# A change to a kernel

A Trainium2 kernel in Tile for eight cores. Each change is traced through the code before it is run; then its result is given, and at the end why.

## The inputs

From the reference program:

~~~python
D_MODEL = 1024
BATCH = 1
SEQ = 512
DEPTH = 2
ATT_HEADS = 8
ATT_HEAD_DIM = 64
ATT_ROPE_DIM = ATT_HEAD_DIM // 4
ATT_ROPE_THETA = 500000.0
DILATED_GROUPS = ((128, 1), (512, 4), (2048, 16))
RET_HEADS = 8
RET_QK_DIM = 64
RET_V_DIM = 2 * RET_QK_DIM
RET_THETA = 10000.0
RET_CHUNK = 128
D_FF = 4 * D_MODEL
PLE_DIM = 256
NORM_EPS = 1e-6
GN_EPS = 1e-5
MASK_VALUE = -1e30
ATT_W = ATT_HEADS * ATT_HEAD_DIM
RET_QK_W = RET_HEADS * RET_QK_DIM
RET_V_W = RET_HEADS * RET_V_DIM
IN_SPLITS = (ATT_W, ATT_W, ATT_W, RET_QK_W, RET_QK_W, RET_V_W, RET_V_W, D_MODEL, D_MODEL)
IN_WIDTH = sum(IN_SPLITS)
kernel_name = "hybrid_dilated_attn_retention_block"
_drawn_inputs = setup_float32
def setup_float32(seed: int = 0) -> dict:
    key = jax.random.key(0)
    ks = jax.random.split(key, 16)
    def dense(k, shape, fan_in):
        return jax.random.normal(k, shape, jnp.float32) * (fan_in ** -0.5)
    def gain(k):
        return 1.0 + 0.05 * jax.random.normal(k, (DEPTH, D_MODEL), jnp.float32)
    expo = 5.0 + jnp.arange(RET_HEADS, dtype=jnp.float32)
    base_logit = jnp.log(jnp.exp2(expo) - 1.0)
    ret_decay_logit = base_logit[None, None, :] + 0.1 * jax.random.normal(ks[10], (DEPTH, 2, RET_HEADS), jnp.float32)
    return {
        "x": jax.random.normal(ks[0], (BATCH, SEQ, D_MODEL), jnp.float32),
        "p": jax.random.normal(ks[1], (DEPTH, BATCH, SEQ, PLE_DIM), jnp.float32),
        "w_in": dense(ks[2], (DEPTH, D_MODEL, IN_WIDTH), D_MODEL),
        "w_att_out": dense(ks[3], (DEPTH, ATT_W, D_MODEL), ATT_W),
        "w_ret_out": dense(ks[4], (DEPTH, RET_V_W, D_MODEL), RET_V_W),
        "w_out": dense(ks[5], (DEPTH, D_MODEL, D_MODEL), D_MODEL),
        "w_mlp_up": dense(ks[6], (DEPTH, D_MODEL, D_FF), D_MODEL),
        "w_mlp_down": dense(ks[7], (DEPTH, D_FF, D_MODEL), D_FF),
        "w_ple_gate": dense(ks[8], (DEPTH, D_MODEL, D_MODEL), D_MODEL),
        "w_ple_proj": dense(ks[9], (DEPTH, PLE_DIM, D_MODEL), PLE_DIM),
        "ret_decay_logit": ret_decay_logit,
        "norm_mix_pre": gain(ks[11]),
        "norm_mix_post": gain(ks[12]),
        "norm_mlp_pre": gain(ks[13]),
        "norm_mlp_post": gain(ks[14]),
        "norm_ple": gain(ks[15]),
    }
def setup_float32(seed=0):
    import zlib
    import numpy as np
    out = dict(_drawn_inputs(seed))
    spreads = {}
    factors = {}
    for name, (base, spread) in spreads.items():
        noise = np.random.default_rng([zlib.crc32(name.encode()), seed]).standard_normal(out[name].shape)
        drawn = base * np.exp(spread * noise) if base else spread * noise
        out[name] = __import__('jax').numpy.asarray(drawn.astype(out[name].dtype))
    for name, factor in factors.items():
        out[name] = (out[name] * factor).astype(out[name].dtype)
    return out
def setup_inputs():
    return {k: jnp.asarray(v).astype(jnp.bfloat16) for k, v in setup_float32(0).items()}
~~~

## The kernel

This version passes the check below. Parts that the changes do not touch are left out, as marked.

~~~python
import numpy as np
import ml_dtypes
from concourse import mybir
import concourse.bass as bass
AF = mybir.ActivationFunctionType
ALU = mybir.AluOpType
BF = mybir.dt.bfloat16
F32 = mybir.dt.float32
AX = ("core_a", "core_b", "hbm")
NEPS, GEPS = 1e-6, 1e-5
L, S, D = 2, 512, 1024
def input_shard_spec():
    return {
        "x": (None, AX, None),
        "p": (None, None, AX, None),
        "w_mlp_up": (None, None, AX),
        "w_mlp_down": (None, AX, None),
        "ret_decay_logit": (None, None, AX),
    }
def _tables():
    pos = np.arange(S).reshape(8, 2, 32).transpose(1, 0, 2).reshape(-1).astype(np.float64)
    cosA = np.ones((128, S))
# ... lines 23 to 45 left out
    code = np.array([255, 0, 53, 84])[m]
# ... lines 47 to 50 left out
    bf = np.concatenate([np.eye(128), perm, sel.reshape(128, 64), np.tile(np.eye(32), (4, 4)) / D, cosA * sc_q, sinA * sc_q, cosA * sc_k, sinA * sc_k], 1)
    return bf.astype(ml_dtypes.bfloat16), code.astype(np.uint8)
def kernel(tc, ins, outs):
    nc = tc.nc
    G = [list(range(8))]
    V, A, T, PO = nc.vector, nc.scalar, nc.tensor, nc.gpsimd
# ... lines 57 to 62 left out
    with ExitStack() as es:
        cp = es.enter_context(tc.sbuf_pool(name="consts", bufs=1))
        wp = es.enter_context(tc.sbuf_pool(name="w", bufs=1))
# ... lines 66 to 70 left out
        ET = mybir.EngineType
        es.enter_context(tc.manual_schedule(engines={ET.PE, ET.Activation, ET.DVE, ET.SP, ET.Pool}))
        def load(o, i, eng=None):
            (eng or nc.sync).dma_start(out=o, in_=i)
        GR = range(2)
        xh = wp.tile([128, 512], BF, name="xh", tag="xh")
        for hf in range(2):
            load(xh[hf * 64:hf * 64 + 64, :], ins["x"][0, :, hf * 512:hf * 512 + 512], (nc.sync, A)[hf])
        cb = cp.tile([128, 2496], BF, name="cb")
        load(cb[:, 0:448], dbf[:, 0:448], A)
        pre = cp.tile([128, 2], F32, name="pre")
        V.memset(pre[:], 0.0)
        A.activation(out=pre[:], in_=pre[:], func=AF.Exp)
        lnm = cp.tile([128, 3, 384], F32, name="lnm")
# ... lines 85 to 87 left out
        nhalf = cp.tile([128, 4], F32, name="nhalf")
        V.memset(nhalf[:], -0.5)
        itab = cp.tile([128, 128], F32, name="itab")
        PO.iota(itab[:], pattern=[[1, 128]], base=128, channel_multiplier=-1, allow_small_or_imprecise_dtypes=True)
        dl = cp.tile([128, 4], BF, name="dl")
        load(dl[:], ins["ret_decay_logit"].rearrange("a b c -> (a b c)").unsqueeze(0).to_broadcast([128, 4]), PO)
        load(cb[:, 448:2496], dbf[:, 448:2496], PO)
        dtab = cp.tile([128, 800], F32, name="dtab")
        for q in range(4):
            PO.iota(dtab[32 * q:32 * q + 32], pattern=[[1, 800]], base=-288 - 64 * q, channel_multiplier=-1, allow_small_or_imprecise_dtypes=True)
        wz = cp.tile([128, 384], BF, name="wz")
        V.memset(wz[:], 0.0)
        m2 = cp.tile([128, 128], F32, name="m2")
        m4 = cp.tile([128, 128], F32, name="m4")
        mt = cp.tile([128, 128], F32, name="mt")
        def add_diag(o, a, b):
            V.tensor_scalar(out=mt[:], in0=itab[:], scalar1=o, scalar2=1.0 / D, op0=ALU.is_equal, op1=ALU.mult)
            V.tensor_tensor(out=a[:], in0=b[:], in1=mt[:], op=ALU.add)
        V.tensor_scalar(out=m2[:], in0=itab[:], scalar1=128.0, scalar2=1.0 / D, op0=ALU.is_equal, op1=ALU.mult)
        add_diag(64.0, m2, m2)
        add_diag(192.0, m2, m2)
        gate_t = cp.tile([1, 32], BF, name="gate_t")
        misc = pk.tile([128, 512], F32, name="misc")
        cnt = {"gate": 0, "stat": 0}
        def gate(t):
            i = cnt["gate"]
            cnt["gate"] += 1
            load(gate_t[0:1, i:i + 1], t)
        def warm(n):
            for _ in range(n):
                T.matmul(misc[:, 128:512], lhsT=wz[:, 0:128], rhs=wz[:], start=True, stop=True)
        gains = {}
        def load_gain(l, nm):
            t = wp.tile([128, 256], BF, name=f"g_{nm}", tag=f"g_{nm}")
            load(t[:], ins[nm][l].rearrange("(q n) -> q n", q=4).unsqueeze(1).to_broadcast([4, 32, 256]))
            gains[nm] = t
        W = {}
        WIN = ((0, 64, 0), (1536, 64, 64), (512, 64, 128), (2048, 64, 192), (1024, 64, 640), (2560, 128, 704),
               (3584, 128, 256), (4608, 256, 384))
        def win_tile():
            return wp.tile([128, 8, 832], BF, name="win", tag="win")
        def load_win(w, l, lo, hi):
            src = ins["w_in"][l]
            for base, wd, dst in WIN[lo:hi]:
                load(w[:, :, dst:dst + wd], src[:, bass.ds(pid * wd + base, wd)].rearrange("(k p) n -> p k n", p=128))
        def load_big(l, key, nm, kt, n, ch, order=None, new=True):
            if new:
                W[key] = wp.tile([128, kt, n], BF, name=key, tag={"wout": "wsq", "wgate": "wsq"}.get(key, key))
            w = W[key]
            src = ins[nm][l].rearrange("(k p) n -> p k n", p=128)
            for k in (order or range(0, kt, ch)):
                load(w[:, k:k + ch, :], src[:, k:k + ch, :])
        gh = wp.tile([128, 512], BF, name="gh", tag="gh")
# ... lines 141 to 144 left out
        def full():
            return pf.tile([128, 512], F32, name="mm", tag="mm")
        def half():
            return full()[:, 0:256]
        def means(s, n=1, m=None):
            i = cnt["stat"] % 32
            cnt["stat"] += 1
            ps = misc[:, 4 * i:4 * i + n]
            parts = s if isinstance(s, list) else [s]
            for k, x in enumerate(parts):
                T.matmul(ps, lhsT=(m or m4)[:], rhs=x, start=k == 0, stop=k == len(parts) - 1)
            return ps
        def small(nm, n=1):
            return sp.tile([128, n], F32, name=nm, tag=nm, bufs=4)
        def sq_sum(src, acc=None, scale=1.0):
            n = src.shape[-1]
            junk = sp.tile([128, 256], BF, name="junk", tag="junk", bufs=2)
            if acc is None:
                acc = small("ss")[:]
            A.activation(out=junk[:, 0:n], in_=src, func=AF.Square, scale=scale, accum_out=acc)
            return acc
        def powr(x, n=1):
            r = small("pw", 4)
            PO.tensor_tensor(out=r[:, 0:n], in0=x, in1=nhalf[:, 0:n], op=ALU.pow)
            return r
        def plus_eps(ps, n=1):
            x = small("rx", 2)
            V.tensor_scalar(out=x[:, 0:n], in0=ps, scalar1=NEPS, scalar2=None, op0=ALU.add)
            return x[:, 0:n]
        KO = (0, 2, 4, 6, 1, 3, 5, 7)
        JS = (slice(0, 128), slice(128, 256))
        def transpose_u(u, uT, j, eng):
            tp = pt.tile([128, 4, 32], BF, name="tp", tag="tp")
            T.transpose(tp[:].rearrange("p q r -> p (q r)"), u[:, JS[j]], ident)
            if eng is A:
                A.copy(out=uT[:, j], in_=tp[:])
            else:
                V.tensor_copy(out=uT[:, j], in_=tp[:])
        def utiles():
            return sp.tile([128, 256], BF, name="u", tag="u", bufs=4), sp.tile([128, 2, 4, 32], BF, name="uT", tag="uT", bufs=4)
        def views(uT):
            return [uT[:, j, q] for j in range(2) for q in range(4)]
        def gather2(srcs, dsts):
            with tc.collective(replica_groups=G, shared_outs=[d[:] for d in dsts], sems=len(dsts)) as cc:
                incs = []
                for s, t, d in zip(cc.sems, srcs, dsts):
                    incs.append(cc.remote_dma_broadcast_einops(d[:], t, remote_sem=s, repeat="R p f -> S p R f"))
                for s, d, i in zip(cc.sems, dsts, incs):
                    cc.wait_inc(s, i, acquire=[d[:]])
        class Exchange:
            def __init__(self, dsts):
                self.cm = tc.collective(replica_groups=G, shared_outs=[d[:] for d in dsts], sems=len(dsts))
                self.cc = self.cm.__enter__()
                self.i = 0
            def send(self, dst, src, **pattern):
                s = self.cc.sems[self.i]
                self.i += 1
                inc = self.cc.remote_dma_broadcast_einops(dst, src, remote_sem=s, **pattern)
                self.cc.wait_inc(s, inc, acquire=[dst])
            def close(self):
                self.cm.__exit__(None, None, None)
        def ua_tiles(g):
            return [ap.tile([128, 8, 128], BF, name=f"ua{g}{j}", tag=f"ua{g}{j}", bufs=2) for j in range(2)]
        def gather_u(X, uT, uas):
            for j in range(2):
                X.send(uas[j][:], uT[:, j].rearrange("p q r -> p (q r)"), repeat="R p f -> S p R f")
            return [u[:, :, 32 * q:32 * q + 32] for u in uas for q in range(4)]
        def row_mm(ps, lts, w, kks, order):
            for kk in kks:
                for q in range(4):
                    T.matmul(ps[32 * q:32 * q + 32, 0:256], lhsT=lts[kk], rhs=w[:, order[kk], 256 * q:256 * q + 256],
                             start=kk == 0, stop=kk == 7, tile_position=(0, 32 * q))
        def scaled_u(h, r, gain):
            u, uT = utiles()
            for j in range(2):
                V.scalar_tensor_tensor(out=u[:, JS[j]], in0=h[:, JS[j]], scalar=r, in1=gain[:, JS[j]], op0=ALU.mult, op1=ALU.mult)
            return u, uT
        warm(9)
        ssx = small("ss")
        xj = sp.tile([128, 512], BF, name="xj", tag="pe")
        A.activation(out=xj[:], in_=xh[:], func=AF.Square, accum_out=ssx[:])
        lg = cp.tile([128, 4], F32, name="lg")
        t0 = cp.tile([128, 4], F32, name="lg0")
        t1 = cp.tile([128, 4], F32, name="lg1")
        V.tensor_copy(out=lg[:], in_=dl[:])
        V.tensor_scalar(out=t0[:], in0=lg[:], scalar1=0.0, scalar2=None, op0=ALU.min)
        V.scalar_tensor_tensor(out=t1[:], in0=t0[:], scalar=2.0, in1=lg[:], op0=ALU.mult, op1=ALU.subtract)
        A.activation(out=t1[:], in_=t1[:], func=AF.Exp)
        xas = [ap.tile([128, 8, 128], BF, name=f"xa{i}", tag=("part00", "part01", "part10", "part11")[i]) for i in range(4)]
        X = Exchange(xas)
        rx = powr(plus_eps(means(ssx[:], 1, m2)))
        warm(3)
        K0 = (0, 4, 1, 5, 2, 6, 3, 7)
        xu = sp.tile([128, 512], BF, name="xu", tag="pe")
        xT = [ap.tile([128, 2, 64], BF, name=f"xT{i}", tag=("qT", "kT", "va", "vr")[i]) for i in range(4)]
        for a, b in ((0, 128), (128, 256), (256, 512)):
            V.scalar_tensor_tensor(out=xu[:, a:b], in0=xh[:, a:b], scalar=rx[:, 0:1], in1=gh[:, a:b], op0=ALU.mult, op1=ALU.mult)
        for i in range(4):
            tp = pt.tile([128, 2, 64], BF, name="tp", tag="tp")
            T.transpose(tp[:].rearrange("p h r -> p (h r)"), xu[:, i * 128:i * 128 + 128], ident)
            if i % 2:
                V.tensor_copy(out=xT[i][:], in_=tp[:])
            else:
                A.copy(out=xT[i][:], in_=tp[:])
        for i in range(4):
            X.send(xas[i][:], xT[i][:].rearrange("p k r -> p (k r)"), repeat="R p f -> S p R f")
        X.close()
        xvs = [x[:, :, 64 * j:64 * j + 64] for x in xas for j in range(2)]
        ua = [[x[:, :, 32 * g:32 * g + 32] for x in xvs] for g in GR]
        V.tensor_scalar(out=t1[:], in0=t1[:], scalar1=1.0, scalar2=None, op0=ALU.add)
        A.activation(out=t1[:], in_=t1[:], func=AF.Ln)
        gate(xT[3][0:1, 1, 0:1])
        code = sp.tile([128, 1152], mybir.dt.uint8, name="code", tag="sm")
        load(code[:], dff[:, :])
        load_win(win, 0, 4, 6)
        load_win(win, 0, 6, 7)
        load_win(win, 0, 7, 8)
        xb = [sp.tile([128, 256], BF, name=f"xb{g}", tag="u", bufs=4) for g in GR]
        for g in GR:
            load(xb[g][:], ins["x"][0, 32 * g:32 * g + 32].rearrange("r (q n) -> q r n", q=4))
        V.tensor_tensor(out=lg[:], in0=t0[:], in1=t1[:], op=ALU.subtract)
        nlg = cp.tile([128, 4], F32, name="nlg")
        V.tensor_scalar(out=nlg[:], in0=lg[:], scalar1=-1.0, scalar2=None, op0=ALU.mult)
        def decay(l):
            e = cp.tile([128, 800], F32, name=f"E{l}", tag="E")
            V.tensor_scalar(out=e[:], in0=dtab[:], scalar1=nlg[:, 2 * l + 1:2 * l + 2], scalar2=None, op0=ALU.mult)
            V.scalar_tensor_tensor(out=e[:], in0=dtab[:], scalar=lg[:, 2 * l:2 * l + 1], in1=e[:], op0=ALU.mult, op1=ALU.min)
            A.activation(out=e[:], in_=e[:], func=AF.Exp)
            return e
        def dist(tab, b):
            o = 288 - 256 * (b % 2) - 32 * (b // 2)
            return tab[:, o:o + 512].rearrange("p (c g r) -> p g c r", g=2, r=32)
        def gcr(t):
            return t.rearrange("p (g c r) -> p g c r", g=2, r=32)
        E = [decay(0)]
        V.tensor_copy(out=m4[:], in_=cb[:, 320:448])
        warm(5)
        COL = {"A": 0, "B": 128, "G": 256, "a": 384, "b": 512}
        def phase(win, ko=KO):
            return {
                "win": win, "ps": {}, "ko": ko,
                "x": [sp.tile([128, 512], BF, name="rp_x", tag="rp_x") for _ in range(2)],
                "qk": [ap.tile([128, 512], BF, name=nm, tag=nm) for nm in ("qT", "kT")],
                "va": ap.tile([128, 4, 2, 64], BF, name="va", tag="va"),
                "vr": ap.tile([128, 4, 128], BF, name="vr", tag="vr"),
                "sg": ap.tile([128, 512], F32, name="sg", tag="sg"),
                "sng": ap.tile([128, 8, 2, 64], BF, name="sng", tag="sng"),
            }
        def gs(g):
            return slice(256 * g, 256 * g + 256)
        def proj(P, nm, g, k0, k1):
            if k0 == 0:
                P["ps"][nm, g] = half()
            ps = P["ps"][nm, g]
            for kk in range(k0, k1):
                T.matmul(ps[:], lhsT=P["win"][:, P["ko"][kk], COL[nm]:COL[nm] + 128], rhs=ua[g][kk], start=kk == 0, stop=kk == 7)
        def ab_evac(P, i, g):
            A.copy(out=P["x"][i][:, gs(g)], in_=P["ps"]["AB"[i], g][:])
        def rope_mm(P, i, g):
            P["ps"]["s", i, g] = sw = half()
            T.matmul(sw[:], lhsT=perm, rhs=P["x"][i][:, gs(g)], start=True, stop=True)
        def rope_dve(P, i, g):
            x, sw = P["x"][i], P["ps"]["s", i, g]
            cos, sin = ((cosq, sinq), (cosk, sink))[i]
            a = sp.tile([128, 256], BF, name="rp_a", tag="rp_a")
            V.tensor_tensor(out=a[:], in0=x[:, gs(g)], in1=cos[:, gs(g)], op=ALU.mult)
            b = sp.tile([128, 256], BF, name="rp_b", tag="rp_b")
            V.tensor_tensor(out=b[:], in0=sw[:], in1=sin[:, gs(g)], op=ALU.mult)
            V.tensor_tensor(out=P["qk"][i][:, gs(g)], in0=a[:], in1=b[:], op=ALU.add)
        def vproj(P, g, hb, k0=0, k1=8):
            if hb == 0 and k0 == 0:
                P["ps"]["v", g] = full()[:, 0:384].rearrange("p (b n) -> p b n", b=2)
            for kk in range(k0, k1):
                for o in range(4):
                    T.matmul(P["ps"]["v", g][32 * o:32 * o + 32, hb], lhsT=ua[g][kk][:, 4 * hb + o, :], rhs=P["win"][:, P["ko"][kk], 640:832],
                             start=kk == 0, stop=kk == 7, tile_position=(0, 32 * o))
        def vevac(P, g):
            pv = P["ps"]["v", g]
            A.copy(out=P["vr"][:, 2 * g:2 * g + 2], in_=pv[:, :, 64:192])
            for dup in range(2):
                A.copy(out=P["va"][:, 2 * g:2 * g + 2, dup], in_=pv[:, :, 0:64])
        def g_act(P, g):
            P["ps"]["t", g] = tg = sp.tile([128, 256], F32, name="tgr", tag="tgr", bufs=3)
            A.activation(out=tg[:], in_=P["ps"]["G", g][:], func=AF.Tanh, scale=0.5)
        def g_dve(P, g):
            V.scalar_tensor_tensor(out=P["sg"][:, gs(g)], in0=P["ps"]["t", g][:], scalar=1.0, in1=P["ps"]["G", g][:], op0=ALU.add, op1=ALU.mult)
        def gab_act(P, i, g):
            A.activation(out=P["sng"][:, :, i, 32 * g:32 * g + 32], in_=P["ps"]["ab"[i], g][:].rearrange("p (s r) -> p s r", s=8), func=AF.Tanh, scale=0.5)
        P = phase(win, K0)
        for k0, k1 in ((0, 2), (2, 4), (4, 8)):
            for nm in "AB":
                for g in GR:
                    proj(P, nm, g, k0, k1)
        for i in range(2):
            for g in GR:
                ab_evac(P, i, g)
        load_big(0, "watt", "w_att_out", 4, 1024, 1)
        load_big(0, "wret", "w_ret_out", 8, 1024, 1)
        load_gain(0, "norm_mix_post")
        load_gain(0, "norm_mlp_pre")
        word = (0, 2, 4, 6, 1, 3, 5, 7)
        for l in range(L):
            last = l + 1 == L
            if l:
                gate(ua_gate)
                load_big(l, "wret", "w_ret_out", 8, 1024, 1)
                load_gain(l, "norm_mix_post")
                load_gain(l, "norm_mlp_pre")
            load_big(l, "wout", "w_out", 8, 1024, 1, order=word[:8 if l else 3])
            rope_mm(P, 0, 0)
            rope_dve(P, 0, 0)
            vproj(P, 0, 0)
            rope_mm(P, 1, 0)
            rope_dve(P, 1, 0)
            if not l:
                lnf = lnm[:].rearrange("p g n -> p (g n)")
                V.tensor_scalar(out=lnf, in0=code[:], scalar1=255.0, scalar2=-1e30, op0=ALU.is_equal, op1=ALU.mult)
                V.scalar_tensor_tensor(out=lnf, in0=code[:], scalar=float(np.log(2.0) / 53), in1=lnf, op0=ALU.mult, op1=ALU.add)
            vproj(P, 0, 1)
            vevac(P, 0)
            if l:
                proj(P, "A", 1, 0, 8)
                ab_evac(P, 0, 1)
                proj(P, "B", 1, 0, 8)
                ab_evac(P, 1, 1)
            rope_mm(P, 0, 1)
# ... lines 371 to 376 left out
            qT, kT = P["qk"]
            va, vr, sg, sng = P["va"], P["vr"], P["sg"], P["sng"]
            sna = ap.tile([128, 8, 64], BF, name="sna", tag="sna")
            snr = ap.tile([128, 8, 64], BF, name="snr", tag="snr")
            rca = ap.tile([128, 8, 64], BF, name="rca", tag="rca")
            rcr = ap.tile([128, 8, 64], BF, name="rcr", tag="rcr")
            rcg = ap.tile([128, 8, 2, 64], BF, name="rcg", tag="rcg")
            X = Exchange([rca, rcr, rcg])
            AT = [None] * 4
            dg, pes = [None] * 4, [None] * 4
            st = {}
            qps, rps, sms = {}, {}, {}
            def qk_mm(b):
                if b < 2:
                    qps[b] = full()
                    rps[b] = full()
                else:
                    rps[b] = full()
                    qps[b] = full()
                T.matmul(qps[b][:], lhsT=qT[0:64, b * 128:b * 128 + 128], rhs=kT[0:64, :], start=True, stop=True)
                T.matmul(rps[b][:], lhsT=kT[64:128, b * 128:b * 128 + 128], rhs=qT[64:128, :], start=True, stop=True)
            def mask_max(b):
                sm = sp.tile([128, 512], F32, name="sm", tag="sm")
                nmax = small("nmax")
                lo, g = 128 - 128 * (b % 2), 1 - b // 2
                V.tensor_tensor_reduce(out=sm[:].rearrange("p (g n) -> p g n", g=2), in0=qps[b][:].rearrange("p (g n) -> p g n", g=2),
                                       in1=lnm[:, g:g + 2, lo:lo + 256], scale=-1.0, scalar=3.0e38,
                                       op0=ALU.add, op1=ALU.min, accum_out=nmax[:])
                sms[b] = (sm, nmax)
            def expo(b):
                sm, nmax = sms[b]
                pe = sp.tile([128, 512], BF, name="pe", tag="pe")
                rs = small("rs")
                A.activation(out=pe[:], in_=sm[:], func=AF.Exp, scale=-1.0, bias=nmax[:], accum_out=rs[:])
                pes[b] = (pe, rs)
            def decay_mul(b):
                at = ap.tile([128, 512], BF, name="AT", tag="AT", bufs=4)
                V.tensor_tensor(out=gcr(at[:]), in0=gcr(rps[b][:]), in1=dist(E[l], b), op=ALU.mult)
                AT[b] = at
            def norm_diag(b, eng=PO):
                d = sp.tile([128, 128], BF, name="dg", tag="dg")
                ri = small("ri")
                V.reciprocal(out=ri[:], in_=pes[b][1][:])
                eng.tensor_scalar(out=d[:], in0=ident, scalar1=ri[:, 0:1], scalar2=None, op0=ALU.mult)
                dg[b] = d
            tps, PTs = {}, {}
            def probs_t(b):
                tp = pt.tile([128, 4, 128], F32, name="tp", tag="tp")
                for kb in range(4):
                    T.matmul(tp[:, kb], lhsT=pes[b][0][:, kb * 128:kb * 128 + 128], rhs=dg[b][:], start=True, stop=True)
                tps[b] = tp
            def probs_c(b):
                PT = sp.tile([128, 4, 128], BF, name="PT", tag="PT")
                A.copy(out=PT[:], in_=tps[b][:])
                PTs[b] = PT
            def pv_mm(b):
                if b == 0:
                    st["ops"] = full()
                ops = st["ops"]
                for kb in range(4):
                    T.matmul(ops[:, b * 128:b * 128 + 128], lhsT=va[:, kb].rearrange("p a b -> p (a b)"), rhs=PTs[b][:, kb], start=kb == 0, stop=kb == 3)
            yvs, grs, dgrs = [], [], []
            nb = sp.tile([128, 4], F32, name="nb", tag="nb")
            z = sp.tile([128, 4, 128], BF, name="z", tag="z", bufs=1)
            def ret_mm(p):
                yv = half()[:].rearrange("p (b e) -> p b e", b=2)
                yvs.append(yv)
                for b in range(2):
                    for jb in range(4):
                        T.matmul(yv[:, b], lhsT=AT[jb][:, (2 * p + b) * 128:(2 * p + b) * 128 + 128], rhs=vr[:, jb], start=jb == 0, stop=jb == 3)
            def ret_norm(p):
                bst = sp.tile([128, 2, 6], F32, name="st", tag="st")
                mv = sp.tile([128, 2, 2], F32, name="mv", tag="mv")
                for b in range(2):
                    V.bn_stats(out=bst[:, b], in_=yvs[p][:, b])
                for b in range(2):
                    V.bn_aggr(out=mv[:, b], in_=bst[:, b])
                gx = sp.tile([128, 2], F32, name="gx", tag="gx")
                V.tensor_scalar(out=gx[:], in0=mv[:, :, 1], scalar1=GEPS, scalar2=None, op0=ALU.add)
                gr = sp.tile([128, 2], BF, name="gr", tag="gr")
                PO.tensor_tensor(out=gr[:], in0=gx[:], in1=nhalf[:, 0:2], op=ALU.pow)
                V.tensor_scalar(out=nb[:, 2 * p:2 * p + 2], in0=mv[:, :, 0], scalar1=-1.0, scalar2=None, op0=ALU.mult)
                for b in range(2):
                    A.activation(out=z[:, 2 * p + b], in_=yvs[p][:, b], func=AF.Identity, bias=nb[:, 2 * p + b:2 * p + b + 1])
                grs.append(gr)
            def ret_diag(p):
                dgr = sp.tile([128, 2, 128], BF, name="dgr", tag="dgr")
                V.tensor_tensor(out=dgr[:], in0=ident.unsqueeze(1).to_broadcast([128, 2, 128]), in1=grs[p][:].unsqueeze(2).to_broadcast([128, 2, 128]), op=ALU.mult)
                dgrs.append(dgr)
            qk_mm(0)
            mask_max(0)
            expo(0)
            decay_mul(0)
            qk_mm(1)
            decay_mul(1)
            mask_max(1)
            expo(1)
            proj(P, "G", 0, 0, 8)
            g_act(P, 0)
            qk_mm(2)
            decay_mul(2)
            norm_diag(0)
            g_dve(P, 0)
            qk_mm(3)
            decay_mul(3)
            norm_diag(1)
            proj(P, "G", 1, 0, 8)
            mask_max(2)
            expo(2)
            mask_max(3)
            probs_t(0)
            probs_c(0)
            g_act(P, 1)
            expo(3)
            g_dve(P, 1)
            ret_mm(0)
            ret_mm(1)
            probs_t(1)
            probs_c(1)
            norm_diag(2, V)
            ret_norm(0)
            norm_diag(3, V)
            ret_norm(1)
            proj(P, "a", 0, 0, 8)
            pv_mm(0)
            probs_t(2)
            probs_c(2)
            pv_mm(1)
            gab_act(P, 0, 0)
            proj(P, "a", 1, 0, 4)
            probs_t(3)
            probs_c(3)
            pv_mm(2)
            proj(P, "a", 1, 4, 8)
            gab_act(P, 0, 1)
            ret_diag(0)
            ret_diag(1)
            zt = pt.tile([128, 4, 128], F32, name="tp", tag="tp")
            pv_mm(3)
            for g in GR:
                A.activation(out=sna[:, :, 32 * g:32 * g + 32], in_=st["ops"][:, gs(g)].rearrange("p (c r) -> p c r", r=32), func=AF.Copy, scale=0.5)
            for b in range(4):
                T.matmul(zt[:, b], lhsT=z[:, b], rhs=dgrs[b // 2][:, b % 2], start=True, stop=True)
            for g in GR:
                V.scalar_tensor_tensor(out=snr[:, :, 32 * g:32 * g + 32], in0=zt[:, 2 * g:2 * g + 2].rearrange("p b (c r) -> p (b c) r", r=32), scalar=0.25,
                                       in1=sg[:, gs(g)].rearrange("p (c r) -> p c r", r=32), op0=ALU.mult, op1=ALU.mult)
            for g in GR:
                proj(P, "b", g, 0, 8)
                gab_act(P, 1, g)
            warm(3)
            X.send(rca[:], sna[:], rearrange="R p S f -> S p R f")
            X.send(rcr[:], snr[:], rearrange="R p S f -> S p R f")
            X.send(rcg[:].rearrange("p s a r -> p s (a r)"), sng[:].rearrange("p s a r -> p s (a r)"), rearrange="R p S f -> S p R f")
            X.close()
            uas = [ua_tiles(g) for g in GR]
            X = Exchange(uas[0] + uas[1])
            gate(snr[0:1, 0, 0:1])
            if not l:
                load_big(l, "wout", "w_out", 8, 1024, 1, order=word[3:], new=False)
            load_big(l, "wproj", "w_ple_proj", 2, 1024, 1)
            pb = wp.tile([64, 256], BF, name="pb", tag="pb")
            load(pb[:], ins["p"][l, 0])
            load_big(l, "wup", "w_mlp_up", 8, 512, 2)
            load_gain(l, "norm_mlp_post")
            load_gain(l, "norm_ple")
            if not l:
                h = []
                for g in GR:
                    hx = ap.tile([128, 256], F32, name=f"h{g}", tag=f"h{g}", bufs=2)
# ... lines 546 to 548 left out
            ak = sp.tile([128, 4, 64], BF, name="ak", tag="ak")
            rv = rca[:].rearrange("p (t o) r -> p t o r", o=2)
            V.tensor_copy(out=ak[0:64], in_=rv[0:64, :, 0])
            V.tensor_copy(out=ak[64:128], in_=rv[64:128, :, 1])
# ... lines 553 to 560 left out
            for i in range(2):
                pbv = half()[:].rearrange("p (c r) -> p c r", c=4)
                pbvs.append(pbv)
                for kk in range(4):
                    ct = 2 * kk + i
                    for t in range(8):
                        T.matmul(pbv[:, kk], lhsT=W["wret"][:, t, ct * 128:ct * 128 + 128], rhs=rcr[:, t, :], start=t == 0, stop=t == 7)
            g12 = sp.tile([128, 256], F32, name="g12", tag="g12", bufs=1)
            hg = [sp.tile([128, 256], F32, name=f"hg{g}", tag=f"hg{g}", bufs=1) for g in GR]
            V.tensor_tensor(out=g12[:], in0=g1[:], in1=g2[:], op=ALU.mult)
            for g in GR:
                V.tensor_tensor(out=hg[g][:], in0=h[g][:], in1=g2[:], op=ALU.mult)
            for i in range(2):
                gt = rcg[:, :, i, :]
                mA = sp.tile([128, 4, 64], F32, name="mA", tag="mA")
                mB = sp.tile([128, 4, 64], F32, name="mB", tag="hp")
                mT = sp.tile([128, 4, 64], BF, name=f"mT{i}", tag=f"mT{i}")
                V.scalar_tensor_tensor(out=mA[:], in0=gt[:, 0:4], scalar=1.0, in1=pavs[i], op0=ALU.add, op1=ALU.mult)
                V.scalar_tensor_tensor(out=mB[:], in0=gt[:, 4:8], scalar=1.0, in1=pbvs[i], op0=ALU.add, op1=ALU.mult)
                V.tensor_tensor(out=mT[:], in0=mA[:], in1=mB[:], op=ALU.add)
                mTs.append(mT)
            mk = [[mTs[i][:, kk, 32 * g:32 * g + 32] for i in range(2) for kk in range(4)] for g in GR]
            ys = [full(), full()]
            MO = (0, 2, 4, 6, 1, 3, 5, 7)
            row_mm(ys[0], mk[0], W["wout"], range(0, 4), MO)
            row_mm(ys[1], mk[1], W["wout"], range(0, 4), MO)
            row_mm(ys[0], mk[0], W["wout"], range(4, 8), MO)
            row_mm(ys[1], mk[1], W["wout"], range(4, 8), MO)
            ss, t2_, t1_, r = [], [], [], []
            for g in GR:
                ss.append(sq_sum(ys[g][:, 0:256]))
                t = sp.tile([128, 256], F32, name="t2", tag="t2")
                V.tensor_tensor(out=t[:], in0=ys[g][:, 0:256], in1=g12[:], op=ALU.mult)
                t2_.append(t)
            for g in GR:
                warm(2)
                r.append(powr(plus_eps(means(ss[g]))))
                t = sp.tile([128, 256], F32, name="t1", tag="t1")
                V.tensor_tensor(out=t[:], in0=ys[g][:, 0:256], in1=g1[:], op=ALU.mult)
                t1_.append(t)
            warm(3)
            ua2 = []
            for g in GR:
                if g:
                    warm(2)
                u, uT = utiles()
                for j in range(2):
                    V.scalar_tensor_tensor(out=u[:, JS[j]], in0=t2_[g][:, JS[j]], scalar=r[g][:, 0:1], in1=hg[g][:, JS[j]], op0=ALU.mult, op1=ALU.add)
                transpose_u(u, uT, 0, A)
                transpose_u(u, uT, 1, A)
                ua2.append(gather_u(X, uT, uas[g]))
            X.close()
            gate(uT[0:1, 1, 3, 0:1])
            load_big(l, "wdn", "w_mlp_down", 4, 1024, 1)
            load_big(l, "wgate", "w_ple_gate", 8, 1024, 1)
            hn = []
            q4s = sp.tile([128, 4], F32, name="q4s", tag="q4s")
            for g in GR:
                t = ap.tile([128, 256], F32, name=f"h{g}", tag=f"h{g}", bufs=2)
                V.scalar_tensor_tensor(out=t[:], in0=t1_[g][:], scalar=r[g][:, 0:1], in1=h[g][:], op0=ALU.mult, op1=ALU.add)
                hn.append(t)
                sq_sum(t[:], q4s[:, g:g + 1])
            h = hn
            tp = pt.tile([128, 2, 64], BF, name="tp", tag="tp")
            for j in range(2):
                T.transpose(tp[:, j], pb[:, j * 128:j * 128 + 128], ident[0:64, 0:64])
            pT = sp.tile([128, 2, 64], BF, name="pT", tag="pT")
            V.tensor_copy(out=pT[:], in_=tp[:])
            plp = full()
            for g in GR:
                for k in range(2):
                    for q in range(4):
                        T.matmul(plp[32 * q:32 * q + 32, gs(g)], lhsT=pT[:, k, 32 * g:32 * g + 32], rhs=W["wproj"][:, k, 256 * q:256 * q + 256],
                                 start=k == 0, stop=k == 1, tile_position=(0, 32 * q))
            for g in GR:
                sq_sum(plp[:, gs(g)], q4s[:, 2 + g:3 + g])
            warm(6)
            if not last:
                E.append(decay(l + 1))
            hT = []
            def hT_make(g):
                t = sp.tile([128, 2, 4, 32], BF, name=f"hT{g}", tag=f"hT{g}", bufs=1)
                transpose_u(h16[g], t, 0, A)
                transpose_u(h16[g], t, 1, A)
                hT.append(views(t))
            hid = [ap.tile([128, 4, 256], BF, name=f"hid{g}", tag=f"hid{g}") for g in GR]
            part = [[ap.tile([128, 2, 512], BF, name=f"part{g}{hf}", tag=f"part{g}{hf}") for hf in range(2)] for g in GR]
            rsd = [[ap.tile([128, n, 512], BF, name=f"rsd{g}{i}", tag=f"rsd{g}{i}") for i, n in enumerate((2, 1, 1))] for g in GR]
            pss = {}
            def up(g, j, ft):
                if j == 0:
                    pss[g, ft] = half()
                for kk in range(4 * j, 4 * j + 4):
                    T.matmul(pss[g, ft][:], lhsT=W["wup"][:, KO[kk], ft * 128:ft * 128 + 128],
                             rhs=ua2[g][kk].rearrange("p s (b a) -> p b s a", b=2), start=kk == 0, stop=kk == 7)
            def relu2(g, ft):
                rl = sp.tile([128, 256], BF, name="rl", tag="rl", bufs=3)
                A.activation(out=rl[:], in_=pss[g, ft][:], func=AF.Relu)
                V.tensor_tensor(out=hid[g][:, ft], in0=rl[:], in1=rl[:], op=ALU.mult)
            def down(ps, g, hf, rb, fts, c=None):
                lo = 512 * hf + (256 * c if c else 0)
                n = 512 if c is None else 256
                for ft in fts:
                    T.matmul(ps[:, 0:n], lhsT=hid[g][:, ft, rb * 128:rb * 128 + 128], rhs=W["wdn"][:, ft, lo:lo + n], start=ft == 0, stop=ft == 3)
            def evac(eng, g, hf, rb, ps, c=None):
                o = part[g][hf][:, rb] if c is None else part[g][hf][:, rb, gs(c)]
                i = ps[:] if c is None else ps[:, 0:256]
                if eng is A:
                    A.copy(out=o, in_=i)
                else:
                    V.tensor_copy(out=o, in_=i)
            def rs_send(g, sel_):
                srcs = (part[g][0][:], part[g][1][:, 0:1], part[g][1][:, 1:2])
                for i in sel_:
                    X.send(rsd[g][i][:], srcs[i], rearrange="R (S a) b n -> S (R a) b n")
            def rs_sum(g, hf, dst=None):
                dst = dst or ys[g]
                for rb in range(2):
                    src = rsd[g][0][:, rb] if hf == 0 else rsd[g][1 + rb][:, 0]
                    for c in range(2):
                        q = 2 * hf + c
                        T.matmul(dst[32 * q:32 * q + 32, 0:256], lhsT=sel[:, rb], rhs=src[:, gs(c)], start=rb == 0, stop=rb == 1, tile_position=(0, 32 * q))
            if last:
                uas = [[wp.tile([128, n, 256], BF, name=f"oa{g}", tag=t)[:, 0:8]] for g, (n, t) in enumerate(((16, "watt"), (32, "wret")))]
            else:
                uas = [ua_tiles(g) for g in GR]
            X = Exchange(rsd[0] + rsd[1] + uas[0] + uas[1])
# ... lines 688 to 690 left out
            x2 = sp.tile([128, 4], F32, name="x2", tag="x2")
            e2 = sp.tile([128, 2], F32, name="e2", tag="e2")
            x24 = sp.tile([128, 2], F32, name="x24", tag="x24")
# ... lines 694 to 697 left out
            x24 = sp.tile([128, 2], F32, name="x24", tag="x24")
            V.tensor_scalar(out=x24[:], in0=x2[:, 0:2], scalar1=4.0, scalar2=None, op0=ALU.mult)
            h16 = []
            for g in GR:
                t = sp.tile([128, 256], BF, name="u", tag="u", bufs=4)
# ... lines 703 to 705 left out
            for g in GR:
                t = ap.tile([128, 256], F32, name=f"pl{g}", tag=f"pl{g}")
# ... lines 708 to 712 left out
            for g in GR:
                t = sp.tile([128, 256], F32, name=f"hpl{g}", tag=f"hg{g}", bufs=1)
# ... lines 715 to 751 left out
            def gate_h(g):
                ps = full()
                row_mm(ps, hT[g], W["wgate"], range(8), KO)
                t = sp.tile([128, 256], F32, name="g1s", tag="t1")
                A.copy(out=t[:], in_=ps[:, 0:256])
                g1s[g] = t
            def ple_t(g, yq=None):
                s3[g] = sp.tile([128, 4], F32, name="s3", tag="s3")
                tbs[g], tTs[g] = utiles()
                for j in range(2):
                    V.tensor_tensor(out=tbs[g][:, JS[j]], in0=ys[g][:, JS[j]], in1=gm[:, JS[j]], op=ALU.mult)
                sq_sum((yq or ys[g])[:, 0:256], s3[g][:, 0:1])
                jk = sp.tile([128, 256], F32, name="jk", tag="t2")
                V.tensor_tensor_reduce(out=jk[:], in0=h[g][:], in1=tbs[g][:], scale=8.0, scalar=0.0, op0=ALU.mult, op1=ALU.add, accum_out=s3[g][:, 1:2])
                sq_sum(tbs[g][:], s3[g][:, 2:3], 2.0)
            def ple_tT(g):
                transpose_u(tbs[g], tTs[g], 0, A)
                transpose_u(tbs[g], tTs[g], 1, V if g == 0 else A)
            sm4 = {}
            def ple_s1(g):
                st4 = means(s3[g][:, 0:3], 3)
                s4 = sp.tile([128, 4], F32, name="s4", tag="s4")
                V.tensor_copy(out=s4[:, 0:3], in_=st4)
                xs_ = small("xs_")
                V.tensor_scalar(out=xs_[:], in0=s4[:, 0:1], scalar1=e2[:, g:g + 1], scalar2=None, op0=ALU.add)
                s_[g] = powr(xs_[:])
                xr = small("xr")
                V.reciprocal(out=xr[:], in_=xs_[:])
                V.scalar_tensor_tensor(out=xr[:], in0=s4[:, 2:3], scalar=xr[:, 0:1], in1=x24[:, g:g + 1], op0=ALU.mult, op1=ALU.add)
                sm4[g] = (s4, xr)
            def ple_s2(g):
                s4, xr = sm4[g]
                xa = small("xa")
                V.scalar_tensor_tensor(out=xa[:], in0=s4[:, 1:2], scalar=s_[g][:, 0:1], in1=xr[:], op0=ALU.mult, op1=ALU.add)
                V.tensor_scalar(out=xa[:], in0=xa[:], scalar1=4 * NEPS, scalar2=None, op0=ALU.max)
                rr[g] = powr(xa[:])
            def ple_g(g, kks):
                if kks[0] == 0:
                    gps[g] = half()
                row_mm(gps[g], views(tTs[g]), W["wgate"], kks, KO)
            tgs = {}
            def ple_f1(g):
                tgs[g] = tg = sp.tile([128, 256], F32, name="tg", tag="tgr", bufs=3)
                hps[g] = sp.tile([128, 256], F32, name="hp", tag="hp")
                for c in JS:
                    V.scalar_tensor_tensor(out=g1s[g][:, c], in0=gps[g][:, c], scalar=s_[g][:, 0:1], in1=g1s[g][:, c], op0=ALU.mult, op1=ALU.add)
                    A.activation(out=tg[:, c], in_=g1s[g][:, c], func=AF.Tanh, scale=rr[g][:, 0:1])
                V.scalar_tensor_tensor(out=hps[g][:], in0=tbs[g][:], scalar=s_[g][:, 0:1], in1=hpl[g][:], op0=ALU.mult, op1=ALU.add)
            def ple_f2(g, i):
                if i == 0:
                    if last:
                        hb[g] = ap.tile([128, 256], BF, name=f"hb{g}")
                    else:
                        h[g] = ap.tile([128, 256], F32, name=f"h{g}", tag=f"h{g}", bufs=2)
                        ss[g] = []
                c, t, tg = JS[i], (hb if last else h)[g], tgs[g]
                V.tensor_tensor(out=tg[:, c], in0=tg[:, c], in1=pl[g][:, c], op=ALU.mult)
                V.tensor_tensor(out=t[:, c], in0=tg[:, c], in1=hps[g][:, c], op=ALU.add)
                if not last:
                    ss[g].append(sq_sum(t[:, c]))
            def out_rows(g):
                oa = uas[g][0]
                X.send(oa, hb[g][:], repeat="R p f -> S p R f")
                for q in range(4):
                    load(out[0].rearrange("(s g r) n -> r g s n", s=8, g=2)[:, g, :, 256 * q:256 * q + 256], oa[32 * q:32 * q + 32], (nc.sync, A)[q % 2] if g else nc.sync)
            rn = {}
            def next_r(g):
                if not last:
                    rn[g] = powr(plus_eps(means(ss[g])))
            uTs = {}
            def next_u(g):
                if last:
                    out_rows(g)
                    return
                u, uT = scaled_u(h[g], rn[g][:, 0:1], gains["norm_mix_pre"])
                transpose_u(u, uT, 0, A)
                transpose_u(u, uT, 1, A)
                uTs[g] = uT
                ua[g] = gather_u(X, uT, uas[g])
# ... lines 831 to 847 left out
            if not last:
                gate(part[1][1][0:1, 1, 0:1])
                load_win(win, l + 1, 6, 8)
                load_big(l + 1, "watt", "w_att_out", 4, 1024, 1)
                P = phase(win)
            gate_h(0)
            ys[1] = full()
            yq = full()
            for hf in range(2):
                for t in (ys[1], yq):
                    rs_sum(1, hf, t)
            ple_t(1, yq)
            ple_g(0, range(8))
            ple_tT(1)
            ple_f1(0)
            ple_s1(1)
            gate_h(1)
            ple_f2(0, 0)
            ple_s2(1)
            ple_f2(0, 1)
            next_r(0)
            ple_g(1, range(8))
            next_u(0)
            ple_f1(1)
            for i in range(2):
                ple_f2(1, i)
            if not last:
                proj(P, "A", 0, 0, 4)
                next_r(1)
                proj(P, "A", 0, 4, 8)
                proj(P, "B", 0, 0, 4)
                next_u(1)
                ua_gate = uTs[1][0:1, 1, 3, 0:1]
                proj(P, "B", 0, 4, 8)
                ab_evac(P, 0, 0)
                ab_evac(P, 1, 0)
            else:
                next_u(1)
            X.close()
~~~

## The check

Each version is built for the chip and then run in the instruction-level simulator with its race detector on. The run must end, and the outputs must be finite and agree with the reference within bounds. A version can fail by a data race, a semaphore race, a deadlock, NaN or inf, wrong values, a read of memory that it has not written, or a refusal by the build. The simulator fills memory that was never written with NaN and refuses most reads of bytes that still belong to an earlier tile. Tile gives a tile its slot at its first write; tiles of one tag take their slots in the order in which the code first writes them, while other ready work may be reordered; a deadlock over slots is found when the kernel is built.

## Change 1, to the kernel above

~~~diff
--- before.py
+++ after.py
@@ -276,6 +276,11 @@
             return tab[:, o:o + 512].rearrange("p (c g r) -> p g c r", g=2, r=32)
         def gcr(t):
             return t.rearrange("p (g c r) -> p g c r", g=2, r=32)
+        lnf = lnm[:].rearrange("p g n -> p (g n)")
+        lnt = wp.tile([128, 2048], F32, name="lnt", tag="wdn")[:, 0:1152]
+        PO.tensor_scalar(out=lnt, in0=code[:], scalar1=255.0, scalar2=-1e30, op0=ALU.is_equal, op1=ALU.mult)
+        PO.tensor_scalar(out=lnf, in0=code[:], scalar1=float(np.log(2.0) / 53), scalar2=None, op0=ALU.mult)
+        PO.tensor_tensor(out=lnf, in0=lnf, in1=lnt, op=ALU.add)
         E = [decay(0)]
         V.tensor_copy(out=m4[:], in_=cb[:, 320:448])
         warm(5)
@@ -288,7 +293,7 @@
                 "va": ap.tile([128, 4, 2, 64], BF, name="va", tag="va"),
                 "vr": ap.tile([128, 4, 128], BF, name="vr", tag="vr"),
                 "sg": ap.tile([128, 512], F32, name="sg", tag="sg"),
-                "sng": ap.tile([128, 8, 2, 64], BF, name="sng", tag="sng"),
+                "sng": [ap.tile([128, 8, 64], BF, name=f"sng{i}", tag=f"sng{i}") for i in range(2)],
             }
         def gs(g):
             return slice(256 * g, 256 * g + 256)
@@ -329,7 +334,8 @@
         def g_dve(P, g):
             V.scalar_tensor_tensor(out=P["sg"][:, gs(g)], in0=P["ps"]["t", g][:], scalar=1.0, in1=P["ps"]["G", g][:], op0=ALU.add, op1=ALU.mult)
         def gab_act(P, i, g):
-            A.activation(out=P["sng"][:, :, i, 32 * g:32 * g + 32], in_=P["ps"]["ab"[i], g][:].rearrange("p (s r) -> p s r", s=8), func=AF.Tanh, scale=0.5)
+            A.activation(out=P["sng"][i][:, :, 32 * g:32 * g + 32], in_=P["ps"]["ab"[i], g][:].rearrange("p (s r) -> p s r", s=8), func=AF.Tanh, scale=0.5)
+        early = set()
         P = phase(win, K0)
         for k0, k1 in ((0, 2), (2, 4), (4, 8)):
             for nm in "AB":
@@ -350,19 +356,19 @@
                 load_big(l, "wret", "w_ret_out", 8, 1024, 1)
                 load_gain(l, "norm_mix_post")
                 load_gain(l, "norm_mlp_pre")
-            load_big(l, "wout", "w_out", 8, 1024, 1, order=word[:8 if l else 3])
+            load_big(l, "wout", "w_out", 8, 1024, 1, order=word)
             rope_mm(P, 0, 0)
             rope_dve(P, 0, 0)
             vproj(P, 0, 0)
             rope_mm(P, 1, 0)
             rope_dve(P, 1, 0)
-            if not l:
-                lnf = lnm[:].rearrange("p g n -> p (g n)")
-                V.tensor_scalar(out=lnf, in0=code[:], scalar1=255.0, scalar2=-1e30, op0=ALU.is_equal, op1=ALU.mult)
-                V.scalar_tensor_tensor(out=lnf, in0=code[:], scalar=float(np.log(2.0) / 53), in1=lnf, op0=ALU.mult, op1=ALU.add)
             vproj(P, 0, 1)
             vevac(P, 0)
             if l:
+                g_dve(P, 0)
+                proj(P, "a", 0, 0, 8)
+                gab_act(P, 0, 0)
+                warm(6)
                 proj(P, "A", 1, 0, 8)
                 ab_evac(P, 0, 1)
                 proj(P, "B", 1, 0, 8)
@@ -380,8 +386,8 @@
             snr = ap.tile([128, 8, 64], BF, name="snr", tag="snr")
             rca = ap.tile([128, 8, 64], BF, name="rca", tag="rca")
             rcr = ap.tile([128, 8, 64], BF, name="rcr", tag="rcr")
-            rcg = ap.tile([128, 8, 2, 64], BF, name="rcg", tag="rcg")
-            X = Exchange([rca, rcr, rcg])
+            rcg = [ap.tile([128, 8, 64], BF, name=f"rcg{i}", tag=f"rcg{i}") for i in range(2)]
+            X = Exchange([rca, rcr] + rcg)
             AT = [None] * 4
             dg, pes = [None] * 4, [None] * 4
             st = {}
@@ -463,6 +469,14 @@
                 dgr = sp.tile([128, 2, 128], BF, name="dgr", tag="dgr")
                 V.tensor_tensor(out=dgr[:], in0=ident.unsqueeze(1).to_broadcast([128, 2, 128]), in1=grs[p][:].unsqueeze(2).to_broadcast([128, 2, 128]), op=ALU.mult)
                 dgrs.append(dgr)
+            def fill(nm, g):
+                if (nm, g) in early:
+                    return
+                proj(P, nm, g, 0, 8)
+                if nm == "G":
+                    g_act(P, g)
+                else:
+                    gab_act(P, "ab".index(nm), g)
             qk_mm(0)
             mask_max(0)
             expo(0)
@@ -470,69 +484,65 @@
             qk_mm(1)
             decay_mul(1)
             mask_max(1)
+            if l:
+                fill("a", 0)
+            else:
+                fill("G", 0)
             expo(1)
-            proj(P, "G", 0, 0, 8)
-            g_act(P, 0)
+            norm_diag(0)
             qk_mm(2)
             decay_mul(2)
-            norm_diag(0)
-            g_dve(P, 0)
             qk_mm(3)
             decay_mul(3)
+            if not l:
+                g_dve(P, 0)
+            probs_t(0)
+            probs_c(0)
             norm_diag(1)
             proj(P, "G", 1, 0, 8)
             mask_max(2)
             expo(2)
             mask_max(3)
-            probs_t(0)
-            probs_c(0)
-            g_act(P, 1)
             expo(3)
-            g_dve(P, 1)
             ret_mm(0)
             ret_mm(1)
             probs_t(1)
             probs_c(1)
             norm_diag(2, V)
-            ret_norm(0)
-            norm_diag(3, V)
-            ret_norm(1)
-            proj(P, "a", 0, 0, 8)
+            g_act(P, 1)
             pv_mm(0)
             probs_t(2)
             probs_c(2)
-            pv_mm(1)
-            gab_act(P, 0, 0)
-            proj(P, "a", 1, 0, 4)
+            ret_norm(0)
+            norm_diag(3, V)
+            fill("a", 0) if not l else fill("a", 1)
             probs_t(3)
             probs_c(3)
+            pv_mm(1)
+            ret_norm(1)
+            g_dve(P, 1)
+            fill("a", 1) if not l else fill("b", 0)
             pv_mm(2)
-            proj(P, "a", 1, 4, 8)
-            gab_act(P, 0, 1)
+            pv_mm(3)
+            for g in GR:
+                A.activation(out=sna[:, :, 32 * g:32 * g + 32], in_=st["ops"][:, gs(g)].rearrange("p (c r) -> p c r", r=32), func=AF.Copy, scale=0.5)
             ret_diag(0)
             ret_diag(1)
+            fill("b", 0) if not l else None
             zt = pt.tile([128, 4, 128], F32, name="tp", tag="tp")
-            pv_mm(3)
-            for g in GR:
-                A.activation(out=sna[:, :, 32 * g:32 * g + 32], in_=st["ops"][:, gs(g)].rearrange("p (c r) -> p c r", r=32), func=AF.Copy, scale=0.5)
             for b in range(4):
                 T.matmul(zt[:, b], lhsT=z[:, b], rhs=dgrs[b // 2][:, b % 2], start=True, stop=True)
             for g in GR:
                 V.scalar_tensor_tensor(out=snr[:, :, 32 * g:32 * g + 32], in0=zt[:, 2 * g:2 * g + 2].rearrange("p b (c r) -> p (b c) r", r=32), scalar=0.25,
                                        in1=sg[:, gs(g)].rearrange("p (c r) -> p c r", r=32), op0=ALU.mult, op1=ALU.mult)
-            for g in GR:
-                proj(P, "b", g, 0, 8)
-                gab_act(P, 1, g)
+            fill("b", 1)
             warm(3)
-            X.send(rca[:], sna[:], rearrange="R p S f -> S p R f")
-            X.send(rcr[:], snr[:], rearrange="R p S f -> S p R f")
-            X.send(rcg[:].rearrange("p s a r -> p s (a r)"), sng[:].rearrange("p s a r -> p s (a r)"), rearrange="R p S f -> S p R f")
+            for d_, s_ in ((rcg[0], sng[0]), (rca, sna), (rcr, snr), (rcg[1], sng[1])):
+                X.send(d_[:], s_[:], rearrange="R p S f -> S p R f")
             X.close()
             uas = [ua_tiles(g) for g in GR]
             X = Exchange(uas[0] + uas[1])
-            gate(snr[0:1, 0, 0:1])
-            if not l:
-                load_big(l, "wout", "w_out", 8, 1024, 1, order=word[3:], new=False)
+            gate(sng[1][0:1, 7, 32:33])
             load_big(l, "wproj", "w_ple_proj", 2, 1024, 1)
             pb = wp.tile([64, 256], BF, name="pb", tag="pb")
             load(pb[:], ins["p"][l, 0])
@@ -571,7 +581,7 @@
             for g in GR:
                 V.tensor_tensor(out=hg[g][:], in0=h[g][:], in1=g2[:], op=ALU.mult)
             for i in range(2):
-                gt = rcg[:, :, i, :]
+                gt = rcg[i]
                 mA = sp.tile([128, 4, 64], F32, name="mA", tag="mA")
                 mB = sp.tile([128, 4, 64], F32, name="mB", tag="hp")
                 mT = sp.tile([128, 4, 64], BF, name=f"mT{i}", tag=f"mT{i}")
@@ -851,36 +861,38 @@
                 load_big(l + 1, "watt", "w_att_out", 4, 1024, 1)
                 P = phase(win)
             gate_h(0)
+            ple_g(0, range(8))
+            ple_f1(0)
+            ple_f2(0, 0)
+            ple_f2(0, 1)
+            gate_h(1)
+            next_r(0)
+            next_u(0)
             ys[1] = full()
             yq = full()
             for hf in range(2):
                 for t in (ys[1], yq):
                     rs_sum(1, hf, t)
             ple_t(1, yq)
-            ple_g(0, range(8))
             ple_tT(1)
-            ple_f1(0)
             ple_s1(1)
-            gate_h(1)
-            ple_f2(0, 0)
             ple_s2(1)
-            ple_f2(0, 1)
-            next_r(0)
             ple_g(1, range(8))
-            next_u(0)
             ple_f1(1)
             for i in range(2):
                 ple_f2(1, i)
             if not last:
-                proj(P, "A", 0, 0, 4)
+                proj(P, "A", 0, 0, 8)
                 next_r(1)
-                proj(P, "A", 0, 4, 8)
                 proj(P, "B", 0, 0, 4)
                 next_u(1)
                 ua_gate = uTs[1][0:1, 1, 3, 0:1]
                 proj(P, "B", 0, 4, 8)
                 ab_evac(P, 0, 0)
                 ab_evac(P, 1, 0)
+                proj(P, "G", 0, 0, 8)
+                g_act(P, 0)
+                early = {("G", 0), ("a", 0)}
             else:
                 next_u(1)
             X.close()
~~~

### Trace

1. Hunks in order.
 - Mask table `lnm` moves from Vector, inside the loop, to GpSimd before `decay(0)`; scratch `lnt` uses tag "wdn".
 - `sng` becomes two tiles [128,8,64] with tags sng0/sng1; `gab_act` indexes them.
 - `early` set added.
 - `wout` is loaded whole at the loop top.
 - For l=1, `g_dve(P, 0)`, `proj a0`, `gab_act(P, 0, 0)` and `warm(6)` are added before A1.
 - `rcg` becomes two tiles; the Exchange has 4 dsts.
 - `fill` added; the attention order is rewritten (mm, tp, pe, dg, PT tags).
 - Four sends in a new order; the gate now reads `sng[1]`; the late `wout` load is dropped; `gt = rcg[i]`.
 - Layer end: group 0 finishes (f1, f2, next_r, next_u) before group 1's `rs_sum`; G0 is projected at the end.

2. Mask table. `code` is loaded from `dff` above the new lines, and `lnm` and `code` are both in scope. `lnt` is 2048 fp32 = 8192 bytes and `wdn` is 4·1024 bf16 = 8192 bytes, so the tag does not grow. Only columns 0:1152 are written, and only those are read. `lnf` has 3·384 = 1152 columns. All operands are SBUF, so GpSimd can reach them. Value: code 255 gives 255·c − 1e30, others code·c, the same sum as before. Does GpSimd read its own output stale? Each core works on its own 16 partitions, as the Trainium skill's GPSIMD Engine Reference says, every operand keeps its partition, and Tile adds the waits for the read after the write. `mask_max` on Vector reads `lnm` through a tracked dependency. The later `load_big(l, "wdn", ...)` takes the slot after `lnt`'s last reader, which precedes it. Does the wait for `code` close a loop? The load sits on SP behind `gate(xT[3]...)`, which needs only the transposed x. No.

3. `sng`/`rcg`. `gab_act` writes `[:, :, 32*g:32*g+32]`, [128,8,32], from a [128,256] half split s=8, r=32. Four calls (i, g) fill both tiles. The send "R p S f -> S p R f" carries f=64 per tile where f=128 carried both. Reader: `gt[:, 0:4]` and `gt[:, 4:8]`, [128,4,64], the old `[:, :, i, :]`. Bytes are unchanged: 2·1024 for 2048. Exchange hands out `sems[self.i]` in send order; four sends meet `sems=len(dsts)`=4, and all cores run the same order, so each semaphore has one send per core. The gate reads element (7, 32), written by the b, g=1 call, which precedes it.

4. Is each gate filled once? l=0: fill G0, G1 direct, a0, a1, b0, b1, with `g_dve` 0 under `if not l` and `g_dve` 1. At the end of layer 0, `early = {("G", 0), ("a", 0)}`: G0 is projected and `g_act` run there, on the new `P`. l=1: `g_dve(P, 0)` and a0 at the top; `fill("a", 0)` returns; G1, a1, b0, b1 follow. All six are made, each once. `fill` reads `early` from the kernel scope at call time, so the new set is seen.

5. Are G0's weights there at the end of layer 0? Columns 256:384 come from WIN index 6, loaded by `load_win(win, l + 1, 6, 8)` earlier in that iteration, after a gate on `part[1][1]`. The same call brings a and b. Nothing in that DMA queue waits on the new `proj`.

6. PSUM mm slots. The buffer count is left out; misc takes one bank, and tp and mm share seven, so five is plausible. First writes at l=0, q before r in `qk_mm`: q0 r0 q1 r1 G0 q2 r2 q3 r3 G1 yv0 yv1 ops a0 a1 b0 b1. As a model, taken in rotation over five:
 - G1 takes G0's slot, released by `g_dve(P, 0)`, which Vector meets before it.
 - yv0 takes q2's, released by `mask_max(2)`; yv1 takes r2's; ops takes q3's (`mask_max(3)`); a0 takes r3's.
 - a1 takes G1's, released by `g_dve(P, 1)` just before.
 - b0 and b1 take yv0's and yv1's, released by `ret_norm`.

 With four and a free pool, at q3 only G0 and q2 stay live, so q3 and r3 fit. No Vector step before each release depends on the blocked matmul.

7. l=1 slots. G0 is live across the boundary; then s, v, s, and `g_dve(P, 0)` follows both `rope_dve` on Vector, none of which needs a0. a0 finds at most G0, s, v, s before it, and `vevac(P, 0)` is ahead of a0. Later a1 comes before `g_dve(P, 1)`: live are yv1, ops, G1, a1 and perhaps yv0. With four, a1 would wait for a release by Vector (yv0's by ScalarE), and those do not need PE work after a1. No cycle.

8. PT order: `probs_c(3)` now precedes `pv_mm(1)` in code. If PT has two slots, does PT3 wait on PT1 for ever? PT1's release is `pv_mm(1)` on TensorE, which needs only `probs_c(1)`; before it on TensorE stand fill a0 or a1 and `probs_t(3)`, which needs the tp slot freed by `probs_c(1)` or (2). ScalarE waiting at `probs_c(3)` holds back none of these. Would the builder accept a release that comes later in the code? The sp default is left out. In the passing code `expo(2)` writes a third `pe` before `probs_t(0)` releases the first, so either the default is three or more, where PT3 finds a slot, or that pattern is accepted. Both cases close the question.

9. `dg` and `pe`: `norm_diag(2, V)` follows `probs_t(0)`; `norm_diag(3, V)` follows `probs_t(1)`; `expo(3)` may wait for `probs_t(1)`, behind `ret_mm`, whose slots come, in step 6's model, from `mask_max(2)` and `decay_mul(2)`. No wait returns to `expo(3)`.

10. ops bank: four `pv_mm` groups in one bank, each started after the previous ended. The Trainium skill's PSUM page says first_mm clears bits, not data, so finished columns stay. The added `warm(6)` writes misc columns 128:512 under Tile's bank ordering, and statistics already in misc keep their data.

11. Layer end. Does `ple_f1(0)` find its inputs? It reads gps[0], g1s[0], s_[0], rr[0], tbs[0], hpl[0]; the last four came before the old `ple_f1(0)` with no printed writer between, so they lie in the left-out lines above. `ple_g(0)` needs tTs[0], equally above. `gate_h(1)` needs hT[1]: no `hT_make` is printed in the tail, so it too is above. `ple_f2(0, ·)` rebinds h[0] only; `ple_t(1)` reads h[1].

12. Rotating tags there. "u" (4): h16_0, h16_1, tbs0, u0, tbs1, u1; tbs1 takes h16_0's slot, read by its transposes earlier. "uT" (4): mid uT0, uT1, tTs0, new uT0, tTs1, new uT1; the reused two were sent in the middle exchange. "pw" (4): s0, rr0, rn0, s1, rr1, rn1; rr1 replaces s0, whose last reader `ple_f1(0)` is done; rn1 replaces rr0, done too. "tgr" (3): f1(0), f1(1), then the early `g_act`; the slots suffice.

13. Cross-core order: `X.send` for `uas[0]` now precedes group 1's `rs_sum`. Group 1's `rs_send` is in lines above, the same on every core. Nothing that the `uas[0]` send needs follows a wait for group 1's result, so even a blocking wait on GpSimd ends. In the last layer `out_rows(0)` moves likewise; SP then waits only for that data.

14. `wout` whole at l=0: "wsq" has no earlier user in the printed lines then, and the second partial load is gone, so all eight k blocks are written once before `row_mm`.

15. Weighed: no certain fault. The riskiest new access is PT3's slot at `probs_c(3)`, closed by `pv_mm(1)` on TensorE depending only on `probs_c(1)`; next is the G0 bank held over the layer boundary, closed by the early `g_dve(P, 0)`. The hidden buffer counts leave some doubt, with a slot deadlock as the likeliest failure. The forecast is a pass.

Verdict before the run: it passes the check (chance of passing: 82 in 100).

### Result

The version passed the check.

## Why change 1 passed

A near version read memory that it had not written, or went out of bounds:

~~~text
concourse.bass_interp.WorkerFailure: Worker process crashed during simulation: 1 (exit code 1), 2 (exit code 1), 3 (exit code 1), 4 (exit code 1), 5 (exit code 1), 6 (exit code 1), 7 (exit code 1), 8 (exit code 1)
Worker 1 raised RuntimeError: Attempt to read data for sbuf tensor sg_1364 (id: 223) accessed memory that's potentially conflicting with
- sg_258 (line 295, id: 49)
(The other workers' errors are in this exception's `raised`, and on stderr.)
~~~

From that version to this one:

~~~diff
--- before.py
+++ after.py
@@ -366,4 +366,8 @@
             vevac(P, 0)
             if l:
+                g_dve(P, 0)
+                proj(P, "a", 0, 0, 8)
+                gab_act(P, 0, 0)
+                warm(6)
                 proj(P, "A", 1, 0, 8)
                 ab_evac(P, 0, 1)
@@ -858,4 +862,11 @@
                 P = phase(win)
             gate_h(0)
+            ple_g(0, range(8))
+            ple_f1(0)
+            ple_f2(0, 0)
+            ple_f2(0, 1)
+            gate_h(1)
+            next_r(0)
+            next_u(0)
             ys[1] = full()
             yq = full()
@@ -864,22 +875,14 @@
                     rs_sum(1, hf, t)
             ple_t(1, yq)
-            ple_g(0, range(8))
             ple_tT(1)
-            ple_f1(0)
             ple_s1(1)
-            gate_h(1)
-            ple_f2(0, 0)
             ple_s2(1)
-            ple_f2(0, 1)
-            next_r(0)
             ple_g(1, range(8))
-            next_u(0)
             ple_f1(1)
             for i in range(2):
                 ple_f2(1, i)
             if not last:
-                proj(P, "A", 0, 0, 4)
+                proj(P, "A", 0, 0, 8)
                 next_r(1)
-                proj(P, "A", 0, 4, 8)
                 proj(P, "B", 0, 0, 4)
                 next_u(1)
@@ -888,4 +891,7 @@
                 ab_evac(P, 0, 0)
                 ab_evac(P, 1, 0)
+                proj(P, "G", 0, 0, 8)
+                g_act(P, 0)
+                early = {("G", 0), ("a", 0)}
             else:
                 next_u(1)
~~~

The easiest place to break was `sg` in the second layer. The attention code runs `g_dve(P, 0)` only under `if not l:`, and for l=1 its filler is `fill("a", 0)` instead of `fill("G", 0)`. Columns 0:256 of the new `sg` therefore depend on lines outside that block: `proj(P, "G", 0, 0, 8)` and `g_act(P, 0)` at the end of layer 0, then the added `g_dve(P, 0)` under `if l:`. The reader is `in1=sg[:, gs(g)]` in the `snr` product.

The near version has the attention block but none of those three lines. No printed line then writes group 0 of the second `sg`. Its message names `sg_1364` being read where `sg_258` may still stand; both come from the one `sg` tag in `phase`, so the likely reader is that product with g=0. The rule, from the task's check, is that most reads of bytes still belonging to an earlier tile are refused.

In this version each of the six gates is made once in each layer. `early` also keeps `fill("a", 0)` from projecting a0 again, since `gab_act(P, 0, 0)` already ran at the top. The weights for G0 arrive with `load_win(win, l + 1, 6, 8)`, before the early projection. The simulator pass does not settle chip behaviour.

The trace in hindsight. The forecast was right. Step 4 decided it: it counted G0 projected at the end of layer 0, `g_dve(P, 0)` at the top of layer 1, and all six gates once. The near run fails exactly where that count comes short, although step 15 ranked the PT slot and the G0 bank first.
Step 6 is right in "q before r in `qk_mm`": for b of 2 and 3 the code calls `rps[b] = full()` first, but a tile gets its slot at its first write, and the matmul into `qps[b]` still comes before the one into `rps[b]`.
Steps 6 and 8 guessed at unseen buffer counts, and step 11 leaned on left-out lines. The pass settles that no slot deadlock arises.

To carry over. When work for a later layer is hoisted out of a block shared by both layers, count for each layer that every column range of the consumed tile is still written once. Check the projection, the activation and the final product separately.
